# A change to a kernel

A Trainium2 kernel in Tile. Each change is traced through the code before it is run; then its result is given, and at the end why.

## The inputs

From the reference program:

~~~python
D_MODEL = 1024
BATCH = 1
SEQ = 256
DEPTH = 1
N_BRANCH = 4
BRANCH_W = D_MODEL // 2
DN_HEADS = 4
DN_DK = BRANCH_W // DN_HEADS
DN_DV = BRANCH_W // DN_HEADS
DN_CHUNK = 64
CONV_W = 4
GM_GROUPS = 4
GM_CH = BRANCH_W // GM_GROUPS
GM_CHUNK = 128
SW_HEADS = 8
SW_KV_HEADS = 2
SW_HD = BRANCH_W // SW_HEADS
SW_WINDOW = 128
SW_BLOCK = 128
MEM_LEN = 256
XM_HEADS = 4
XM_HD = BRANCH_W // XM_HEADS
EPS = 1e-6
NEG_INF = -1e30
IN_SPLITS = [
    3 * BRANCH_W,
    BRANCH_W,
    DN_HEADS,
    DN_HEADS,
    2 * BRANCH_W,
    BRANCH_W,
    SW_HEADS * SW_HD,
    SW_KV_HEADS * SW_HD,
    SW_KV_HEADS * SW_HD,
    BRANCH_W,
    XM_HEADS * XM_HD,
    BRANCH_W,
    N_BRANCH * D_MODEL,
]
D_IN = sum(IN_SPLITS)
DEPTH_2 = 2
N_MIXERS = 2
RMS_EPS = 1e-6
FFN_HIDDEN = 2816
Q_BLOCK = 128
NEG = -1e30
MLA_HEADS = 16
MLA_Q_LORA = 384
MLA_KV_LORA = 256
MLA_NOPE = 64
MLA_ROPE = 32
MLA_V = 64
ROPE_THETA = 10000.0
NSA_HEADS = 16
NSA_GROUPS = 4
NSA_QK = 64
NSA_V = 64
def setup_inputs(seed=0):
    out = dict(first_inputs(seed))
    for name, value in second_inputs(seed + 1).items():
        if name != "x":
            out[name + "_2"] = value
    return out
def setup_inputs(seed=0):
    import zlib
    import numpy as np
    out = dict(_drawn_inputs(seed))
    spreads = {}
    factors = {'norm_mem': 5.956,
     'sinks': 6.086,
     'ffn_norm_a_2': 8.0,
     'mix_norm_2': 8.0,
     'ffn_norm_b_2': 8.0,
     'final_norm_2': 32.648,
     'mla_q_norm_2': 8.0,
     'mla_kv_norm_2': 8.0,
     'nsa_cmp_pos_k_2': 22.44,
     'nsa_cmp_pos_v_2': 30.912,
     'rel_bias_2': 4.884}
    for name, (base, spread) in spreads.items():
        noise = np.random.default_rng([zlib.crc32(name.encode()), seed]).standard_normal(out[name].shape)
        drawn = base * np.exp(spread * noise) if base else spread * noise
        out[name] = __import__('jax').numpy.asarray(drawn.astype(out[name].dtype))
    for name, factor in factors.items():
        out[name] = (out[name] * factor).astype(out[name].dtype)
    return out
~~~

## The kernel

This version passes the check below. Parts that the changes do not touch are left out, as marked.

~~~python
import math
from contextlib import ExitStack
import numpy as np
import concourse.bass as bass
import concourse.tile as tile
from concourse import mybir
from concourse._compat import with_exitstack
F32 = mybir.dt.float32
F32R = mybir.dt.float32r
BF = mybir.dt.bfloat16
AF = mybir.ActivationFunctionType
OP = mybir.AluOpType
AX = mybir.AxisListType
P = 128
# ... lines 15 to 24 left out
def _const_table(names):
    at, cols = {}, []
    def put(name, a):
# ... lines 28 to 34 left out
        cols.append(a)
    i = np.arange(P)
    put("ident", np.eye(P))
    put("triu", i[:, None] <= i[None, :])
# ... lines 39 to 46 left out
    while b < P:
        same = (i[:, None] // (2 * b)) == (i[None, :] // (2 * b))
        lv.append(same & (i[:, None] % (2 * b) < b) & (i[None, :] % (2 * b) >= b))
# ... lines 50 to 66 left out
_TABLE, _AT = _const_table(("ident", "triu", "ones", "cos", "sin"))
_TABLE2, _AT2 = _const_table(("decay_mask", "zero", "causal", "slide_prev", "slide_own", "levels", "bucket"))
def bcast_rows(ap1d, n):
    return bass.AP(tensor=ap1d.tensor, offset=ap1d.offset, ap=[[0, P], [1, n]])
# ... lines 71 to 73 left out
def two_blocks_kernel(ctx: ExitStack, tc: tile.TileContext, a, cst_dram, cst2_dram, out):
    nc = tc.nc
    ve, sc, pe, gp = nc.vector, nc.scalar, nc.tensor, nc.gpsimd
    con = ctx.enter_context(tc.tile_pool(name="con", bufs=1))
# ... lines 78 to 81 left out
    dram = ctx.enter_context(tc.tile_pool(name="dram", bufs=1, space=bass.MemoryType.DRAM))
    def dbg(name, ap):
        if DEBUG is not None:
            d = nc.dram_tensor("dbg_" + name, [int(s) for s in ap.shape], F32, kind="ExternalOutput").ap()
            nc.sync.dma_start(d, ap)
            DEBUG.append("dbg_" + name)
    def acc():
        return psum.tile([P, 512], F32, name="acc", bufs=2)
    def tr():
        return psum.tile([P, 512], F32, name="tr", bufs=2)
# ... lines 92 to 106 left out
    pending, beside = [], []
    pace = [1]
    def drip():
        for _ in range(pace[0]):
            step()
    def step():
        f = pending.pop(0) if pending else None
        if f:
            f()
        elif beside:
            g = beside.pop(0)
            try:
                next(g)
                beside.append(g)
            except StopIteration:
                pass
    def idle(n):
        for _ in range(n):
            yield
    def flush():
        while pending:
            step()
    def launch(g):
        beside.append(g)
        return g
    def finish(g):
        while g in beside:
            step()
        flush()
    def until(cond):
        while not cond():
            assert pending or beside
# ... lines 139 to 147 left out
    def C(name, lo=0, hi=None):
        c0, c1 = _AT[name]
        return cst[:, c0 + lo:(c1 if hi is None else c0 + hi)]
    ident = C("ident")
# ... lines 152 to 173 left out
    def units(W, r0, nk, c0, n, far=False):
        per_unit = min(nk, 2048 // n)
        out_ = []
        for k0 in range(0, nk, per_unit):
            m = min(per_unit, nk - k0)
            h, l = unit(W, r0 + k0 * P, m, c0, n, far=far)
            out_.append([(h[:, k, :], l[:, k, :]) for k in range(m)])
        return out_
    def mm3(ps, ah, al, bh, bl, start, stop):
        pe.matmul(ps, ah, bh, start=start, stop=False)
        drip()
        pe.matmul(ps, ah, bl, start=False, stop=False)
        drip()
        pe.matmul(ps, al, bh, start=False, stop=stop)
# ... lines 188 to 202 left out
    class Product:
# ... lines 204 to 208 left out
        def run(self, t, u):
            k0 = sum(len(v) for v in self.us[:u])
            if t not in self.banks:
                self.banks[t] = [self.ps_of() for _ in self.segs]
# ... lines 213 to 236 left out
    def ts(x, nk, W, r0, c0, n, evac, ps_of=acc):
        pr = Product(x, nk, W, r0, c0, n, lambda t, g, p: evac(t, p), ps_of=ps_of)
        for t in range(2):
            for u in range(len(pr.us)):
                pr.run(t, u)
    def ws(x, nk, W, r0, c0, n, evac):
        w = 512 if nk <= 4 else 256
        for j0 in range(0, n, w):
            h, l = unit(W, r0, nk, c0 + j0, w)
            for j1 in range(0, w, 256):
                pv = acc().rearrange("p (j t) -> p j t", j=2)
                for j in range(2):
                    js = slice(j1 + j * P, j1 + (j + 1) * P)
                    for k in range(nk):
                        xh, xl = (v[:, k % v.shape[1], :] for v in x[k // x[0][0].shape[1]])
                        mm3(pv[:, j, :], h[:, k, js], l[:, k, js], xh, xl, k == 0, k == nk - 1)
                evac((j0 + j1) // P, 2, pv)
    def ws2(x, nk, W, r0, c0, n, into, evac=None, scale=None):
        w = 512 if nk <= 4 else 256
        for j0 in range(0, n, w):
            h, l = unit(W, r0, nk, c0 + j0, w)
            for j1 in range(0, w, 256):
                b = (j0 + j1) // P
                dst = into(b)
                for j in range(2):
                    js = slice(j1 + j * P, j1 + (j + 1) * P)
                    ps = acc()
                    for k in range(nk):
                        pair = x[k // x[0][0].shape[1]]
                        kk = k % pair[0].shape[1]
                        for part in ("hl" if k == 0 else "lh"):
                            if part == "h":
                                pe.matmul(ps, h[:, k, js], pair.both(kk), start=k == 0, stop=k == nk - 1)
                                drip()
                            else:
                                pe.matmul(ps[:, :T], l[:, k, js], pair[0][:, kk, :], start=False, stop=False)
                            drip()
                    d = dst[:, j, :]
                    if scale is None:
                        sc.copy(d, ps[:, T:])
                        ve.tensor_add(d, d, ps[:, :T])
                    else:
                        sc.activation(d, ps[:, T:], AF.Copy, scale=scale)
                        ve.scalar_tensor_tensor(d, ps[:, :T], scale, d, op0=OP.mult, op1=OP.add)
                if evac:
                    evac(b, 2, dst)
    def rstd(ss, eps, n=1):
        r = small.tile([P, n], F32, name=f"rstd{n}")
        gp.tensor_scalar(r, ss, eps, None, op0=OP.add)
        gp.tensor_tensor(r, r, nhalf[:, :n], op=OP.pow)
        return r
    def sumsq(src, dst, scale):
        n = src.shape[-1]
        junk = per.tile([P, 512], BF, name="junk", bufs=1)
        sc.activation(junk[:, :n], src, AF.Square, scale=scale, accum_out=dst)
    def rstd2(ss, eps):
        r = small.tile([P, 1], F32, name="rstd1")
        gp.tensor_scalar(r, ss[:, 0:1], ss[:, 1:2], eps, op0=OP.add, op1=OP.add)
        gp.tensor_tensor(r, r, nhalf[:, :1], op=OP.pow)
        return r
    def rstd_of(src, eps):
        ss = small.tile([P, 2], F32, name="ss2")
        for m in range(2):
# ... lines 300 to 313 stand in the diff
        per_pair = dst[0][0].shape[1]
        for b0 in range(0, nb, 4):
            w = min(4, nb - b0)
            def after(ps, b0=b0, w=w):
                pv = ps[:, :w * P].rearrange("p (b n) -> p b n", b=w)
                k = col0 + b0
                pair, k = dst[k // per_pair], k % per_pair
                h = pair[0][:, k:k + w, t * P:(t + 1) * P]
                l = pair[1][:, k:k + w, t * P:(t + 1) * P]
                sc.copy(h, pv)
                ve.tensor_sub(l, pv, f32(h))
            pending.extend(transposes(lambda b, b0=b0: src[:, (b0 + b) * P:(b0 + b + 1) * P], w, after))
        if wait is None:
            flush()
    def xpair():
        return [Pair(per.tile([P, 8, 2, T], F32R, name="xT", bufs=1))]
    def ypair():
        h = per.tile([P, 4, T], F32R, name="yTh", bufs=2)
        l = per.tile([P, 4, T], F32R, name="yTl", bufs=2)
        return (h, l)
    def gain(ap1d, n=D):
        g = per.tile([P, D], F32, name="gain", bufs=1)
        nc.sync.dma_start(g[:, :n], bcast_rows(ap1d, n))
        return g[:, :n]
    halves = [slice(0, 512), slice(512, 1024)]
    def norm_T(src, g, dst, t, wait=None):
        r = rstd_of([src[:, m] for m in halves], EPS)
        for i, m in enumerate(halves):
            xn = per.tile([P, 512], F32, name="xn", bufs=2)
            last = ve.scalar_tensor_tensor(xn, src[:, m], r, g[:, m], op0=OP.mult, op1=OP.mult)
            split_T(xn, 4, dst, t, 4 * i, wait if i == 0 or wait is None else 0)
        return last.ins
    class Normed:
        def __init__(self, ap1d):
            self.ap, self.x = ap1d, None
        def load(self):
            self.g = gain(self.ap)
        def __call__(self, t, lag=LAG_NORM):
            if self.x is None:
                self.x = xpair()
            flush()
            with tc.high_priority(offset=100):
                norm_T(res[:, t, :], self.g, self.x, t, lag)
    def silu2(dst, ps, ph):
        th = ph.tile([P, 512], F32, name="th", bufs=2)
        n = 1
        for s in ps.shape[1:]:
            n *= s
        thv = th[:, :n]
        if len(ps.shape) == 3:
            thv = thv.rearrange("p (a b) -> p a b", a=ps.shape[1])
        sc.activation(thv, ps, AF.Tanh, scale=0.5)
        ve.scalar_tensor_tensor(dst, thv, 1.0, ps, op0=OP.add, op1=OP.mult)
    def gelu2(dst, src, ph, w=512):
        n = src.shape[-1]
        q = ph.tile([P, w], F32, name="th", bufs=2)
        sc.activation(q[:, :n], src, AF.Square)
        ve.tensor_scalar(q[:, :n], q[:, :n], 0.044715, 1.0, op0=OP.mult, op1=OP.add)
        ve.tensor_mul(q[:, :n], q[:, :n], src)
        sc.activation(q[:, :n], q[:, :n], AF.Tanh, scale=math.sqrt(2.0 / math.pi))
        ve.scalar_tensor_tensor(dst, q[:, :n], 1.0, src, op0=OP.add, op1=OP.mult)
    identb = con.tile([P, P], BF)
    DECAY, CAUSAL, CAUSAL2, SLIDE = maskb[:, 0, :], maskb[:, 2, :], maskb[:, 1:3, :], maskb[:, 3:5, :]
    def attention(quads, mm, pool, evac, bufs=3, couples=(), twins=None):
        n = len(quads)
        pr, pT = {}, {}
        for i in range(n + 2):
# ... lines 381 to 387 stand in the diff
                def after(pt, i=i, nb=nb):
                    pT[i - 1] = pool.tile([P, 512], F32, name="pT", bufs=bufs)
                    evac(pT[i - 1][:, :nb * P], pt[:, :nb * P])
                pending.extend(transposes(lambda b: p[:, b * P:(b + 1) * P], nb, after))
                yield
            if i < n:
                while len(quads[i]) > 3 and not quads[i][3]():
                    yield
                if i not in pr:
# ... lines 397 to 408 stand in the diff
    def first(nxt):
        w_in = a["w_in"][0]
        px = ExitStack()
        ph = px.enter_context(tc.tile_pool(name="b1", bufs=1))
        mm, po = mixer_banks(px, ("mm", 2), ("po", 2))
        xT = xpair()
        def za_unit(k0, nk):
            h, l = unit(w_in, k0 * P, nk, 1536, 520, [slice(k, k + 1) for k in range(nk)])
            return [(h[:, k, :], l[:, k, :]) for k in range(nk)]
        psx = ExitStack()
        pst = psx.enter_context(tc.tile_pool(name="start", bufs=1))
        gain_pre = gain(a["norm_pre"][0])
        with tc.high_priority(offset=100):
            normed = norm_T(res[:, 0, :], gain_pre, xT, 0)
        with tc.issue_after(normed):
            us = [za_unit(0, 3)]
        nc.sync.dma_start(res[:, 1, :], a["x"][0, P:T, :])
        us += [za_unit(3, 3), za_unit(6, 2)]
        norm_T(res[:, 1, :], gain_pre, xT, 1, 16)
        nc.sync.dma_start(cst[:, P:], cst_dram[:, P:])
        ve.tensor_copy(identb, ident)
        mk = pst.tile([P, 5, P], F32)
        c0 = _AT2["decay_mask"][0]
        nc.sync.dma_start(mk, cst2_dram[:, c0:c0 + 5 * P].rearrange("p (m n) -> p m n", m=5))
        ve.tensor_copy(maskb, mk)
        psx.close()
        def hb(col):
            return col[:, :, None].to_broadcast([P, 4, P])
        def heads4(ap):
            return ap.rearrange("p (h n) -> p h n", h=4)
        y = {}
        def z_ws(name, c0):
            z = ph.tile([P, 4, T], F32, name="y_" + name)
            y[name] = z
            ws(xT, 8, w_in, 0, c0, 512, lambda j0, w, pv: silu2(z[:, j0:j0 + w, :], pv, ph))
        bl = ph.tile([P, 2, 8], F32)
        y["a"] = ph.tile([P, 2, 512], F32, name="y_a")
        def ev_za(t, g, p):
            if g == 0:
                silu2(y["a"][:, t, 0:256], p, ph)
            else:
                silu2(y["a"][:, t, 256:512], p[:, 0:256], ph)
                ve.tensor_copy(bl[:, t, :], p[:, 256:264])
        bk = iter((acc, acc, mm, mm))
        pr = Product(xT, 8, w_in, 0, 1536, 520, ev_za, segs=[(0, 256), (256, 520)], ps_of=lambda: next(bk)(), us=us)
        in_turns([(pr, u) for u in range(len(pr.us))])
        few = ph.tile([P, 104], F32)
        alog, dtb = few[:, 96:100], few[:, 100:104]
        nc.sync.dma_start(alog, bcast_rows(a["a_log"][0], 4))
        nc.sync.dma_start(dtb, bcast_rows(a["dt_bias"][0], 4))
        snk = ph.tile([P, 8], F32)
        nc.sync.dma_start(snk, bcast_rows(a["sinks"][0], 8))
        gmn = ph.tile([P, 512], F32)
        wsT = ph.tile([P, 4, P], F32)
        dnh = ph.tile([P, P], F32)
        cwT = ph.tile([P, 48], F32)
        spbT = ph.tile([P, 4], F32)
        with tc.tile_pool(name="b1_in", bufs=1) as pi:
            cw = pi.tile([48, P], F32)
            nc.sync.dma_start(cw, a["conv_w"][0].rearrange("k (j p) -> (k j) p", p=P))
            spb = pi.tile([4, P], F32)
            nc.sync.dma_start(spb, a["spatial_b"][0])
            dnn = pi.tile([P, P], F32)
            nc.sync.dma_start(dnn, bcast_rows(a["dn_norm"][0], P))
            spw = pi.tile([P, 4, P], F32)
            nc.sync.dma_start(spw, a["spatial_w"][0].rearrange("g p q -> p g q"))
            nc.sync.dma_start(gmn, bcast_rows(a["gm_norm"][0], 512))
            ps = tr()
            pe.transpose(ps[:, :48], cw, ident[:48, :48])
            ve.tensor_copy(cwT, ps[:, :48])
            ps = tr()
            pe.transpose(ps[:, :4], spb, ident[:4, :4])
            ve.tensor_copy(spbT, ps[:, :4])
            ps = tr()
            for g in range(4):
                pe.transpose(ps[:, g * P:(g + 1) * P], spw[:, g, :], ident)
            ve.tensor_mul(wsT, ps.rearrange("p (g n) -> p g n", g=4),
                          C("triu")[:, None, :].to_broadcast([P, 4, P]))
            ve.tensor_scalar(dnh, dnn, 0.5, None, op0=OP.mult)
        pdx = ExitStack()
        pd = pdx.enter_context(tc.tile_pool(name="dn", bufs=1))
        qk = pd.tile([P, 8, T], F32)
        v2 = pd.tile([P, 4, T], F32)
        pb = pdx.enter_context(tc.tile_pool(name="spatial", bufs=1))
        pc = pdx.enter_context(tc.tile_pool(name="conv", bufs=2))
        pi = pdx.enter_context(tc.tile_pool(name="inv", bufs=1))
        def mat(name, bufs=2):
            return pi.tile([P, 4, P], F32, name=name, bufs=bufs)
        def convolve(c):
            dst = v2 if c == 2 else qk[:, 4 * c:4 * c + 4]
            def ev(j0, w, pv):
                xpad = pc.tile([P, 2, T + 3], F32, name="xpad")
                gp.memset(xpad[:, :, 0:3], 0.0)
                with tc.high_priority(offset=400):
                    sc.copy(xpad[:, :, 3:3 + T], pv)
                for j in range(2):
                    ch = 4 * c + j0 + j
                    d = dst[:, j0 + j, :]
                    sc.activation(d, xpad[:, j, 0:T], AF.Copy, scale=cwT[:, ch:ch + 1])
                    for k in range(1, 4):
                        ve.scalar_tensor_tensor(d, xpad[:, j, k:k + T], cwT[:, 12 * k + ch:12 * k + ch + 1], d,
                                                op0=OP.mult, op1=OP.add)
                silu2(dst[:, j0:j0 + w, :], dst[:, j0:j0 + w, :], ph)
                if c < 2:
                    norms(c, j0)
            ws(xT, 8, w_in, 0, 512 * c, 512, ev)
        def norms(c, j0):
            sq = mat("Dm" if c else "Em").rearrange("p h n -> p (h n)")
            sc.activation(sq.rearrange("p (j t) -> p j t", j=2), qk[:, 4 * c + j0:4 * c + j0 + 2, :], AF.Square)
            box = []
            def one(i):
                if i == 0:
                    box.append(tr())
                pe.matmul(box[0][:, i:i + 1], sq[:, i * P:(i + 1) * P], C("ones", 0, 1), start=True, stop=True)
                if i == 3:
# ... lines 524 to 530 stand in the diff
        gcn = few[:, 72:80]
        egc, egc2, ks, ea = (few[:, 80 + 4 * i:84 + 4 * i] for i in range(4))
        q, k = qk[:, 0:4, :], qk[:, 4:8, :]
        E_of = {}
        def decays():
            sc.activation(be, bl[:, :, 0:4], AF.Tanh, scale=0.5)
            ve.tensor_scalar(be, be, 0.5, 0.5, op0=OP.mult, op1=OP.add)
            ve.tensor_add(u, bl[:, :, 4:8], dtb[:, None, :].to_broadcast([P, 2, 4]))
            ve.scalar_tensor_tensor(ab, u, -1.0, u, op0=OP.mult, op1=OP.max)
            sc.activation(ab, ab, AF.Exp, scale=-1.0)
            sc.activation(ab, ab, AF.Ln, bias=1.0)
            ve.scalar_tensor_tensor(u, u, 0.0, ab, op0=OP.max, op1=OP.add)
            sc.activation(ea, alog, AF.Exp)
            ve.scalar_tensor_tensor(gg, u, -1.0, ea[:, None, :].to_broadcast([P, 2, 4]), op0=OP.mult, op1=OP.mult)
            yield from idle(20)
            ps = tr()
            pe.matmul(ps[:, :8], C("triu"), gg.rearrange("p t h -> p (t h)"), start=True, stop=True)
            ve.tensor_scalar(gcn, ps[:, :8], -1.0, None, op0=OP.mult)
            sc.activation(egc, ps[:, 4:8], AF.Exp)
            ve.tensor_scalar(egc2, egc, 2.0, None, op0=OP.mult)
            dbg("gcn", gcn)
# ... lines 552 to 562 stand in the diff
                    sc.activation(E[:, h, :], ps[:, h * P:(h + 1) * P], AF.Exp, bias=gcn[:, 4 * t + h:4 * t + h + 1])
                if t == 0:
                    ve.tensor_add(ks, heads4(ps)[:, :, P - 1], gcn[:, 0:4])
# ... lines 566 to 574 stand in the diff
            lvl = pi.tile([P, 7 * P], BF)
            for i in (0, 3):
                w = (min(i + 4, 7) - i) * P
                lv = per.tile([P, 512], F32, name="xn", bufs=2)
                c0 = _AT2["levels"][0] + i * P
                nc.sync.dma_start(lv[:, :w], cst2_dram[:, c0:c0 + w])
                gp.tensor_copy(lvl[:, i * P:i * P + w], lv[:, :w])
            def level(n):
                return lvl[:, n * P:(n + 1) * P][:, None, :].to_broadcast([P, 4, P])
            AT, LT = [mat("At"), mat("At")], [mat("Lt"), mat("Lt")]
            ve.reciprocal(cc, ssq[:, 1])
            ve.tensor_mul(cc, cc, be)
            ve.tensor_scalar(hcc, cc, 0.5, None, op0=OP.mult)
            gp.tensor_tensor(inv_r.rearrange("p t h -> p (t h)"), ssq[:, 1].rearrange("p t h -> p (t h)"),
                             nhalf[:, 0:1].to_broadcast([P, 8]), op=OP.pow)
            ve.tensor_mul(inv_r, inv_r, ssq[:, 1])
            st = []
            for t in range(2):
                E = E_of[t]
                At, Lt = AT[t], LT[t]
# ... lines 595 to 603 stand in the diff
                                                op0=OP.mult, op1=OP.mult)
                Dm, Em = mat("Dm"), mat("Em")
                O = mat("Ob")
                ve.tensor_mul(O, Lt, level(0))
                ve.tensor_sub(Em, ident[:, None, :].to_broadcast([P, 4, P]), O)
                pending.extend(transposes(lambda h, Em=Em: Em[:, h, :], 4,
                                          lambda ps, Dm=Dm: ve.tensor_copy(Dm, heads4(ps))))
                st.append((Dm, Em))
            yield
            for lv in range(1, 7):
                b = 1 << lv
                Vs = []
                def first_half(ap):
                    return ap.rearrange("p h (m s c) -> p h m s c", s=2, c=b)[:, :, :, 0, :]
                def compact(ap):
                    return ap[:, 0:256].rearrange("p (h m c) -> p h m c", h=4, c=b)
                for t in range(2):
                    Dm, Em = st[t]
                    O = mat("Ob")
# ... lines 623 to 640 stand in the diff
                    yield
            while "v" not in convolved:
                yield
            vt = [mat("Lt"), mat("Lt")]
            kd = mat("V")
            for t in range(2):
                pending.extend(transposes(lambda h, t=t: v2[:, h, t * P:(t + 1) * P], 4,
                                          lambda ps, t=t: ve.tensor_mul(vt[t], heads4(ps), hb(inv_r[:, t, :]))))
            pending.extend(transposes(lambda h: k[:, h, 0:P], 4,
                                      lambda ps: ve.tensor_mul(kd, heads4(ps), hb(ks))))
            yield
            E0, E1 = st[0][1], st[1][1]
            U0 = mat("Ob")
            p = yield from per_head(lambda h: E0[:, h, :], lambda h: vt[0][:, h, :])
            ve.tensor_mul(U0, p, hb(hcc[:, 0, :]))
            yield
            S1 = mat("V")
            p = yield from per_head(lambda h: kd[:, h, :], lambda h: U0[:, h, :])
            sc.copy(S1, p)
            o0 = mat("Dm")
            p = yield from per_head(lambda h: AT[0][:, h, :], lambda h: U0[:, h, :])
            sc.copy(o0, p)
            yield
            U1 = mat("Ob")
            p = yield from per_head(lambda h: k[:, h, P:T], lambda h: S1[:, h, :])
            ve.tensor_mul(U1, p, hb(egc2))
            ve.tensor_sub(U1, vt[1], U1)
            yield
            V1 = mat("Ob")
            p = yield from per_head(lambda h: E1[:, h, :], lambda h: U1[:, h, :])
            ve.tensor_mul(V1, p, hb(hcc[:, 1, :]))
            o1 = mat("Dm")
            p = yield from per_head(lambda h: q[:, h, P:T], lambda h: S1[:, h, :])
            ve.tensor_mul(o1, p, hb(egc))
            yield
            p = yield from per_head(lambda h: AT[1][:, h, :], lambda h: V1[:, h, :])
            ve.tensor_add(o1, o1, p)
            yield
            for t, o in ((0, o0), (1, o1)):
                ss = small.tile([P, 4], F32, name="ss4")
                for h in range(4):
                    sumsq(o[:, h, :], ss[:, h:h + 1], 128.0 ** -0.5)
                ve.scalar_tensor_tensor(ss, ssq[:, 0, t, :], 128.0 * EPS, ss, op0=OP.mult, op1=OP.add)
                r = rstd(ss, 0.0, 4)
                yv = heads4(y["a"][:, t, :])
                ve.tensor_mul(o, o, hb(r))
                ve.tensor_mul(o, o, dnh[:, None, :].to_broadcast([P, 4, P]))
                ve.tensor_mul(yv, yv, o)
                yield
        convolved = set()
        dec = launch(decays())
        convolve(1)
        convolve(0)
        finish(dec)
        dn = launch(deltanet())
        pace[0] = 2
        convolve(2)
        convolved.add("v")
        y["b"] = ph.tile([P, 2, 512], F32, name="y_b")
        vn = pb.tile([P, 2, 512], F32)
        ts(xT, 8, w_in, 0, 2568, 512, lambda t, p: gelu2(vn[:, t, :], p, ph))
        ts(xT, 8, w_in, 0, 2056, 512, lambda t, p: gelu2(y["b"][:, t, :], p, ph))
        def spatial():
            for t in range(2):
                ss = small.tile([P, 1], F32, name="ss1")
                sumsq(vn[:, t, :], ss, 512.0 ** -0.5)
# ... lines 707 to 716 stand in the diff
                                            op0=OP.add, op1=OP.mult)
        sp = launch(spatial())
        z_ws("c", 4360)
        z_ws("m", 5384)
        def ev_zb(t, p):
            yb = y["b"][:, t, :]
            silu2(vn[:, t, :], p, ph)
            ve.scalar_tensor_tensor(yb, vn[:, t, :], 0.25, yb, op0=OP.mult, op1=OP.mult)
        finish(sp)
        ts(xT, 8, w_in, 0, 3080, 512, ev_zb)
        finish(dn)
        dbg("ya", y["a"])
        dbg("yb", y["b"])
        pdx.close()
        pace[0] = 2
        pb = px.enter_context(tc.tile_pool(name="attn1", bufs=1))
        qs = pb.tile([P, 4, T], F32)
        ksT = pb.tile([P, 2, 2, T], F32)
        gp.memset(ksT, 0.0)
        vs = pb.tile([P, 2, P], F32)
        mkT = pb.tile([P, 4, T], F32)
        mv = pb.tile([P, 2, 512], F32)
        xq = pb.tile([P, 4, T], F32)
        pqx = ExitStack()
        pq = pqx.enter_context(tc.tile_pool(name="mem", bufs=1))
        memx = pq.tile([P, 2, D], F32)
        for t in range(2):
            nc.sync.dma_start(memx[:, t, :], a["mem"][0, t * P:(t + 1) * P, :])
        g2 = gain(a["norm_mem"][0])
        mT = [ypair(), ypair()]
        norm_T(memx[:, 0, :], g2, mT, 0, 40)
        ws(xT, 8, w_in, 0, 3592, 512, lambda j0, w, pv: sc.copy(qs[:, j0:j0 + w, :], pv))
        norm_T(memx[:, 1, :], g2, mT, 1, 16)
        def ev_kv(t, p):
            kk = pb.tile([P, 2, 2, 64], F32, name="kk", bufs=2)
            sc.copy(kk, p[:, 0:P].rearrange("p (g n) -> p g n", g=2)[:, :, None, :].to_broadcast([P, 2, 2, 64]))
            sc.copy(vs[:, t, :], p[:, P:2 * P])
            pending.extend([None] * 6)
            def after(ps):
                for b in range(2):
                    bs = slice(64 * b, 64 * b + 64)
                    sc.copy(ksT[bs, :, b, t * P:(t + 1) * P], ps[bs, :T].rearrange("p (g n) -> p g n", g=2))
            pending.extend(transposes(lambda g: kk[:, g].rearrange("p a n -> p (a n)"), 2, after))
        ts(xT, 8, w_in, 0, 4104, 256, ev_kv)
        def scale_rows(p, nh, w, sm):
            rv = small.tile([P, 4], F32, name="rv4")
            ve.reciprocal(rv[:, :nh], sm[:, :nh])
            for i in range(nh):
                ve.tensor_scalar(p[:, i * w:(i + 1) * w], p[:, i * w:(i + 1) * w], rv[:, i:i + 1], None, op0=OP.mult)
        def gated(name, t, bank):
            yt = y[name][:, :, t * P:(t + 1) * P]
            ve.scalar_tensor_tensor(yt, heads4(bank), 0.5, yt, op0=OP.mult, op1=OP.mult)
        def sliding_quads():
            quads = []
            for t in range(2):
                nb = t + 1
                nh = 4 // nb
                w = nb * P
                box = {}
                for h0 in range(0, 8, nh):
                    def scores(s, t=t, w=w, nh=nh, h0=h0):
                        s = s.rearrange("p (i n) -> p i n", i=nh)
                        mask = SLIDE if t else CAUSAL
                        for i in range(0, nh, 2):
# ... lines 781 to 783 left out
                            for j in range(2):
                                pe.matmul(s[:, i + j, :], identb, mask, start=False, stop=j == 1)
# ... lines 786 to 801 left out
                    def values(pT, t=t, nb=nb, nh=nh, h0=h0, box=box):
                        if h0 == 0:
                            box[0] = po()
                        o = box[0]
                        for i0 in range(0, nh, 2):
                            k = (h0 + i0) // 2
                            kv = slice(64 * (k // 2), 64 * (k // 2) + 64)
                            for b in range(nb):
                                for j in range(2):
                                    pe.matmul(o[64 * j:64 * j + 64, k * P:(k + 1) * P], vs[:, b, kv],
                                              pT[:, ((i0 + j) * nb + b) * P:((i0 + j) * nb + b + 1) * P],
# ... lines 813 to 816 left out
                    quads.append((scores, softmax, values))
            return quads
# ... lines 819 to 826 left out
        def memory_quads():
            quads = []
            for t in range(2):
                box = {}
                for h0 in (0, 2):
# ... lines 832 to 844 left out
                    def values(pT, t=t, h0=h0, box=box):
                        if h0 == 0:
                            box[0] = po()
                        o = box[0]
                        for i in range(2):
                            h = h0 + i
                            for b in range(2):
                                pe.matmul(o[:, h * P:(h + 1) * P], mv[:, b, h * P:(h + 1) * P],
                                          pT[:, (i * 2 + b) * P:(i * 2 + b + 1) * P], start=b == 0, stop=b == 1)
# ... lines 854 to 856 left out
                    quads.append((scores, softmax, values))
            return quads
        memory = attention(memory_quads(), mm, pb, ve.tensor_copy, 2)
# ... lines 860 to 866 left out
        def split(src, dst):
            sc.copy(dst[0], src)
            ve.tensor_sub(dst[1], src, f32(dst[0]))
        for at, (br, name) in enumerate([(1, "b"), (2, "c"), (0, "a"), (3, "m")]):
# ... lines 871 to 881 left out
            for n in range(2):
# ... lines 883 to 885 left out
                if at == 3:
                    moT.append(ypair())
# ... lines 888 to 914 left out
        pr = Product(moT, 8, a["w_out"][0], 0, 0, D, ev, segs=[(0, 512), (512, 1024)], ps_of=lambda: next(banks)())
# ... lines 916 to 918 left out
    def ffn(i, which, xn, nxt, aside=None):
# ... lines 920 to 967 left out
        for c, (c0, n) in enumerate(chunks):
            hT = hidden(c0, n) if c else first_hidden(c0, n)
            if prev is not None and c < len(chunks) - 1:
# ... lines 971 to 974 left out
            elif prev is not None:
# ... lines 976 to 993 left out
    class AddOut:
# ... lines 995 to 997 left out
        def done(self, t, u, bank):
            w = bank.shape[1] // P
            pv = bank.rearrange("p (k n) -> p k n", k=w)
# ... lines 1001 to 1004 left out
        def __call__(self, banks, last):
# ... lines 1006 to 1011 left out
            pr = Product(self.oT, 8, self.W, 0, 0, D, ev, segs=[(0, 512), (512, 1024)], ps_of=lambda: next(b)(), us=us)
# ... lines 1013 to 1017 left out
    def mla(xn, nxt):
# ... lines 1019 to 1031 left out
        cos, sin = (C(s).rearrange("p (t n) -> p t n", t=2) for s in ("cos", "sin"))
# ... lines 1033 to 1039 left out
        def rope(x1, x2, o1, o2, t, nh):
            cb = cos[:, t, None, :].to_broadcast([P, nh, 16])
            sb = sin[:, t, None, :].to_broadcast([P, nh, 16])
# ... lines 1043 to 1061 left out
        pr = Product(xT, 8, w_in, 0, 0, 672, ev_in, segs=[(0, 384), (384, 672)], ps_of=lambda: next(b)())
# ... lines 1063 to 1067 left out
        def heads_T(src, dst, t, copy):
            pending.extend([None] * 4)
            pending.extend(transposes(
                lambda i: src[:, i, :], 4,
                lambda ps: copy(dst[:, :, t * P:(t + 1) * P], ps[:96].rearrange("p (h n) -> p h n", h=4)), 96))
        w_uk, w_uq = {}, {}
        def uk(c, t):
# ... lines 1075 to 1087 left out
            gp.tensor_copy(kc[:, :, 64:96], kr[:, t, None, :].to_broadcast([P, 4, 32]))
# ... lines 1089 to 1104 left out
        box = {}
        def quad(t, c, h0=0):
# ... lines 1107 to 1110 left out
            def scores(s):
                s = s.rearrange("p (i n) -> p i n", i=nh)
                for i in range(nh):
                    pe.matmul(s[:, i, :], qTs[c][:, h0 + i, t * P:(t + 1) * P], kTs[c][:, h0 + i, 0:w],
                              start=True, stop=False)
                    pe.matmul(s[:, i, :], identb, (CAUSAL2 if t else CAUSAL), start=False, stop=True)
# ... lines 1117 to 1129 left out
            def values(pT):
                if h0 == 0:
                    box[t, c] = po()
                ps = box[t, c]
                for i0 in range(0, nh, 2):
                    k = (h0 + i0) // 2
                    for b in range(nb):
                        for i in (i0, i0 + 1):
                            half = slice(64 * (i - i0), 64 * (i - i0) + 64)
                            pe.matmul(ps[half, k * P:(k + 1) * P], vts[c][:, b, h0 + i, :],
                                      pT[:, (i * nb + b) * P:(i * nb + b + 1) * P], start=b == 0, stop=b == nb - 1)
# ... lines 1141 to 1163 left out
    def rel_table():
        rx = ExitStack()
        pr = rx.enter_context(tc.tile_pool(name="rel", bufs=1))
# ... lines 1167 to 1171 left out
        ps = tr()
# ... lines 1173 to 1175 left out
        one = dram.tile([16, 384], F32)
        nc.sync.dma_start(one, vr)
        src = one[:, :]
        skew = dram.tile([P, 16, 384], F32)
        nc.sync.dma_start(skew, bass.AP(tensor=src.tensor, offset=src.offset, ap=[[0, P], [384, 16], [1, 384]]))
        rx.close()
        return skew
    def nsa(xn, nxt, skew):
# ... lines 1184 to 1186 left out
        twins = twin_banks(nx)
# ... lines 1188 to 1192 left out
        nc.sync.dma_start(Bt, bass.AP(tensor=sk.tensor, offset=sk.offset + 127, ap=[[16 * 384 - 1, P], [384, 16], [1, T]]))
# ... lines 1194 to 1203 left out
        pk = cx.enter_context(tc.tile_pool(name="cmp", bufs=1))
        c2s = [pk.tile([P, 4, T], F32, name=f"c2{i}") for i in range(2)]
        def ev_c(t, p):
            for which in range(2):
                kv_c = pk.tile([P, 4, 2, 64], F32, name="kv_c", bufs=2)
                sc.copy(kv_c, p[:, which * 256:(which + 1) * 256].rearrange("p (g n) -> p g n", g=4)[:, :, None, :]
                        .to_broadcast([P, 4, 2, 64]))
                def after(ps, c2=c2s[which]):
                    pv = ps.rearrange("p (g n) -> p g n", g=4)
                    sc.copy(c2[0:64, :, t * P:(t + 1) * P], pv[0:64])
                    if t == 0:
                        ve.tensor_copy(c2[64:128, :, 0:P - 1], pv[64:128, :, 1:P])
                    else:
                        ve.tensor_copy(c2[64:128, :, P - 1:T - 1], pv[64:128])
                pending.extend(transposes(lambda g, kv_c=kv_c: kv_c[:, g].rearrange("p a n -> p (a n)"), 4, after))
        vv["s"] = pn.tile([P, 2, 256], F32, name="vs")
        vv["w"] = pn.tile([P, 2, 256], F32, name="vw")
        def ev_keys(t, p, br):
            kk = pk.tile([P, 4, 2, 64], F32, name="kk", bufs=1)
            sc.copy(kk, p[:, 0:256].rearrange("p (g n) -> p g n", g=4)[:, :, None, :].to_broadcast([P, 4, 2, 64]))
            pending.extend([None] * 4)
            pending.extend(transposes(
# ... lines 1226 to 1237 left out
        early = twins()
        bs, bw = iter((acc, lambda: early[0])), iter((acc, lambda: early[1], wo1, po1))
        pr_s = Product(xT, 8, w_in, 0, 1536, 512, ev_s, ps_of=lambda: next(bs)())
        pr_w = Product(xT, 8, w_in, 0, 2048, 560, ev_w, segs=[(0, 256), (256, 560)], ps_of=lambda: next(bw)())
        in_turns([(pr_s, 0), (pr_s, 1), (pr_w, 0), (pr_w, 1), (pr_w, 2)])
        ts(xT, 8, w_in, 0, 1024, 512, ev_c)
        def compress():
            w2, posT = [], []
            for which in range(2):
                x = "kv"[which]
                w2.append(pk.tile([P, P], F32, name="w2" + x))
# ... lines 1249 to 1252 left out
                ps = tr()
                pe.transpose(ps[:, :16], pos, ident[:16, :16])
                posT.append(pk.tile([P, 16], F32, name="posT" + x))
                ve.tensor_copy(posT[which], ps[:, :16])
            yield from idle(4)
            hidden = po()
            for j0 in range(0, 16, 4):
                w1, fl = [], []
                for which in range(2):
                    x = "kv"[which]
                    w1.append(pk.tile([P, 4, P], F32, name="w1" + x, bufs=2))
# ... lines 1264 to 1266 left out
                    fl.append(f)
# ... lines 1268 to 1272 left out
                yield from idle(4)
# ... lines 1274 to 1283 left out
            yield from idle(16)
            ps = tr()
            pe.transpose(ps[:, :P], h2, ident)
# ... lines 1287 to 1290 left out
            ve.tensor_scalar(hd[:, :, :, 0:16],
                             ps[:, 64:P].rearrange("p (g n) -> p g n", g=4)[:, :, None, :].to_broadcast([P, 4, 4, 16]),
                             0.5, None, op0=OP.mult)
            yield from idle(8)
# ... lines 1295 to 1319 left out
        bank = {}
        def quad(t, hh, k, g, brs):
# ... lines 1322 to 1350 left out
            def values(pT):
                final = brs[-1] == 2 and g == 1 and k == 1
                region = slice((2 * g + k) * P, (2 * g + k + 1) * P)
                for x, bi in enumerate(brs):
                    for b in range(t + 1):
                        for i in range(2):
                            e = (i * n + x) * (t + 1) + b
                            pe.matmul(bank[t, hh][64 * i:64 * i + 64, region],
                                      vv[" sw"[bi]][:, b, (hh // 4 + g) * 64:(hh // 4 + g + 1) * 64],
                                      pT[:, e * P:(e + 1) * P],
                                      start=False, stop=final and x == n - 1 and b == t)
                        yield
                if final:
                    add_out.done(t, hh // 4, bank[t, hh])
                    done.add((t, hh))
            return scores, softmax, values, lambda: hh in ready
        def compressed(t, hh):
# ... lines 1368 to 1377 left out
            def softmax(s, p):
# ... lines 1379 to 1385 left out
                ve.tensor_sub(pcv, pcv, cm[:, :, None].to_broadcast([P, 8, nn]))
# ... lines 1387 to 1393 left out
                ve.tensor_mul(pcv, pcv, rv[:, :, None].to_broadcast([P, 8, nn]))
            def values(pT):
                bank[t, hh] = po()
                for g in range(2):
                    for k in range(2):
                        pe.matmul(bank[t, hh][:, (2 * g + k) * P:(2 * g + k + 1) * P],
                                  vbd[:, hh // 4 + g, k].rearrange("p a n -> p (a n)"), pT[:, g * P:(g + 1) * P],
# ... lines 1401 to 1403 left out
        def attend():
            quads, couples = [], set()
            for hh in (0, 8):
                for t in range(2):
                    quads.append(compressed(t, hh))
                    for brs in ([(1,), (2,)] if t else [(1, 2)]):
                        for g in range(2):
                            couples.add(len(quads))
                            quads += [quad(t, hh, k, g, brs) for k in range(2)]
            return attention(quads, None, pa, sc.copy, 4, couples, twins)
# ... lines 1414 to 1418 left out
        def twin(i):
            if not late:
                late.extend(twins())
# ... lines 1422 to 1448 left out
    ffn(0, "b", n2, n3, lambda: skew.append(rel_table()))
# ... lines 1450 to 1473 left out
def kernel(**inputs):
    from concourse.bass_utils import run_bass_kernel_spmd as _run
# ... lines 1476 to 1481 left out
~~~

## The check

Each version is built for the chip and then run in the instruction-level simulator with its race detector on. The run must end, and the outputs must be finite and agree with the reference within bounds. A version can fail by a data race, a semaphore race, a deadlock, NaN or inf, wrong values, a read of memory that it has not written, or a refusal by the build. The simulator fills memory that was never written with NaN and refuses most reads of bytes that still belong to an earlier tile. Tile gives a tile its slot at its first write; tiles of one tag take their slots in the order in which the code first writes them, while other ready work may be reordered; a deadlock over slots is found when the kernel is built.

## Change 1, to the kernel above

~~~diff
--- before.py
+++ after.py
@@ -300,14 +300,12 @@
             sumsq(src[m], ss[:, m:m + 1], 1.0 / 32.0)
         return rstd2(ss, eps)
     def transposes(src, n, after, m=P):
-        box = []
-        def one(b):
-            if b == 0:
-                box.append(tr())
-            pe.transpose(box[0][:m, b * P:(b + 1) * P], src(b), ident)
-            if b == n - 1:
-                after(box[0])
-        return [lambda b=b: one(b) for b in range(n)]
+        def all_():
+            bank = tr()
+            for b in range(n):
+                pe.transpose(bank[:m, b * P:(b + 1) * P], src(b), ident)
+            after(bank)
+        return [lambda: None] * (n - 1) + [all_]
     def split_T(src, nb, dst, t, col0=0, wait=None):
         if wait is not None:
             pending.extend([None] * wait)
@@ -381,7 +379,10 @@
             if 2 <= i:
                 while i - 2 not in pT:
                     yield
-                yield from quads[i - 2][2](pT.pop(i - 2))
+                yield from idle(3)
+                for _ in quads[i - 2][2](pT.pop(i - 2)):
+                    pass
+                yield
             if 1 <= i <= n:
                 p = pr.pop(i - 1)
                 nb = quads[i - 1][4] if len(quads[i - 1]) > 4 else 4
@@ -397,12 +398,11 @@
                     group = (i, i + 1) if i in couples else (i,)
                     banks = twins()[:len(group)] if twins else [mm()]
                     turns = zip(*[quads[g][0](s) for g, s in zip(group, banks)])
-                    while True:
-                        with tc.high_priority(offset=60 if twins else 0):
-                            more = next(turns, None)
-                        if more is None:
-                            break
-                        yield
+                    yield from idle(1)
+                    with tc.high_priority(offset=60 if twins else 0):
+                        for _ in turns:
+                            pass
+                    yield
                     for g, s in zip(group, banks):
                         pr[g] = pool.tile([P, 512], F32, name="pr", bufs=bufs)
                         quads[g][1](s, pr[g])
@@ -524,7 +524,7 @@
                     ve.tensor_scalar(ssq[:, c, :, j0:j0 + 2], box[0][:, 0:4].rearrange("p (j t) -> p t j", j=2),
                                      4.0 * EPS, None, op0=OP.add)
             pending.extend([None] * 8)
-            pending.extend([lambda i=i: one(i) for i in range(4)])
+            pending.extend([lambda: None] * 3 + [lambda: [one(i) for i in range(4)]])
         ssq = few[:, 0:16].rearrange("p (c t h) -> p c t h", c=2, t=2)
         be, cc, hcc, inv_r, gg, u, ab = (few[:, 16 + 8 * i:24 + 8 * i].rearrange("p (t h) -> p t h", t=2)
                                          for i in range(7))
@@ -552,11 +552,12 @@
             yield from idle(20)
             for t in range(2):
                 ps = po()
+                yield from idle(3)
+                pe.matmul(heads4(ps), identb, DECAY[:, None, :].to_broadcast([P, 4, P]), start=True, stop=False)
                 for h in range(4):
-                    o = ps[:, h * P:(h + 1) * P]
-                    pe.matmul(o, gg[:, t, h:h + 1].to_broadcast([P, P]), C("triu"), start=True, stop=False)
-                    pe.matmul(o, identb, DECAY, start=False, stop=True)
-                    yield
+                    pe.matmul(ps[:, h * P:(h + 1) * P], gg[:, t, h:h + 1].to_broadcast([P, P]), C("triu"),
+                              start=False, stop=h == 3)
+                yield
                 E = mat("V")
                 E_of[t] = E
                 for h in range(4):
@@ -566,9 +567,10 @@
                     sc.activation(ks, ks, AF.Exp)
         def per_head(lhs, rhs):
             p = po()
+            yield from idle(3)
             for h in range(4):
                 pe.matmul(p[:, h * P:(h + 1) * P], lhs(h), rhs(h), start=True, stop=True)
-                yield
+            yield
             return heads4(p)
         def deltanet():
             yield from idle(20)
@@ -595,9 +597,10 @@
                 sl = slice(t * P, (t + 1) * P)
                 for h0 in (0, 2):
                     pv = mm().rearrange("p (h m n) -> p h m n", h=2, m=2)
+                    yield
                     for h in (h0, h0 + 1):
                         pe.matmul(pv[:, h - h0], k[:, h, sl], qk[:, h:h + 5:4, sl], start=True, stop=True)
-                        yield
+                    yield
                     ve.tensor_mul(At[:, h0:h0 + 2], pv[:, :, 0, :], E[:, h0:h0 + 2])
                     for h in (h0, h0 + 1):
                         ve.scalar_tensor_tensor(Lt[:, h], pv[:, h - h0, 1, :], cc[:, t, h:h + 1], E[:, h],
@@ -623,18 +626,20 @@
                     ve.tensor_mul(O, LT[t], level(lv))
                     p = po()
                     pv, dv = compact(p), first_half(Dm)
+                    yield from idle(3)
                     for h in range(4):
                         pe.matmul(pv[:, h], O[:, h, :], dv[:, h], start=True, stop=True)
-                        yield
+                    yield
                     V = pi.tile([P, 4, 64], F32, name="Vc", bufs=2)
                     sc.copy(V.rearrange("p h n -> p (h n)"), p[:, 0:256])
                     Vs.append(V)
                 for t in range(2):
                     Dm, Em = st[t]
                     p = po()
+                    yield from idle(3)
                     for h in range(4):
                         pe.matmul(p[:, h * 64:(h + 1) * 64], Em[:, h, :], Vs[t][:, h, :], start=True, stop=True)
-                        yield
+                    yield
                     ve.tensor_sub(first_half(Dm), first_half(Dm), compact(p))
                     pending.extend(transposes(lambda h, Dm=Dm: Dm[:, h, :], 4,
                                               lambda ps, Em=Em: sc.copy(Em, heads4(ps))))
@@ -707,10 +712,11 @@
                 r = rstd(ss, 4.0 * EPS)
                 ve.scalar_tensor_tensor(vn[:, t, :], vn[:, t, :], r, gmn, op0=OP.mult, op1=OP.mult)
                 ps = mm()
+                yield from idle(3)
                 for g in range(4):
                     gs = slice(g * P, (g + 1) * P)
                     pe.matmul(ps[:, gs], wsT[:, g, :], vn[:, t, gs], start=True, stop=True)
-                    yield
+                yield
                 for g in range(4):
                     yb = y["b"][:, t, g * P:(g + 1) * P]
                     ve.scalar_tensor_tensor(yb, ps[:, g * P:(g + 1) * P], spbT[:, g:g + 1], yb,
~~~

### Trace

1. Hunks in order.
 - `transposes`: one entry that takes `tr()`, does n transposes and calls `after`, preceded by n-1 `lambda: None`. Touches tag `tr` (2 banks) and `pending`.
 - `attention` values: `idle(3)`, then the whole values generator drained, then one yield. Touches `pT` and the po banks.
 - `attention` scores: banks taken, `idle(1)`, `turns` drained inside one `high_priority`, one yield. Touches mm or twin banks.
 - `norms`: 3 no-ops, then all four `one(i)`. Touches `tr`, `sq`, `ssq`.
 - `decays`: one matmul of DECAY broadcast over 4 heads with start, then four `gg` matmuls with start=False. Touches one po bank.
 - `per_head`, the two level loops: po tile, `idle(3)`, four matmuls, yield.
 - `deltanet` first loop: mm tile, yield, two matmuls, yield.
 - `spatial`: mm tile, `idle(3)`, four matmuls, yield.

2. `transposes`. Does the padding change who runs when? `step` does `f = pending.pop(0)`; `if f: f()`, else a beside generator advances. `lambda: None` is truthy, so it uses a step without resuming a generator, exactly as a real transpose did. With None there, a generator would have run early. For n=4 the entries are 4 before and after, and `after` runs in entry 4 in both. For n=2 (`ev_kv`) entry 2 in both. n=1 gives an empty list plus `[all_]`, also right.

3. Source lifetimes. Transposes 0 to 2 move later, to the position of transpose 3. The source tile's last read in code order is therefore where it was. For `xn` (bufs=2), both tiles of `norm_T(res[:, 1, :], ..., 16)` are last read at the same pending positions, so a third `xn` meets the same releases.

4. Late binding. `lambda b: p[:, b * P:(b + 1) * P]` reads the generator's variable `p`. Could `p` be rebound before the entry runs? At i=1 `p = pr.pop(0)`; at i=2 the code first stays in `while i - 2 not in pT: yield` with key 0, which only `after` sets, and `after` follows the last transpose. At i=n+1 the pop of pr[n-1] is likewise preceded by pT[n-1-...]: the key awaited there is n-1, while the entry just finished belongs to n-1.

5. Correction to step 4: at iteration i the key awaited is i-2 and the transposes queued at iteration i-1 set key (i-1)-1 = i-2. So each rebinding waits for the previous entry. At i=n+1 the awaited key is n-1, and its setter was queued at i=n; the pop is guarded by `1 <= i <= n` and does not occur. Closed. In `deltanet`, `Em=Em`, `Dm=Dm`, `t=t` are bound as defaults; `k` and `v2` are not rebound.

6. In-place sources. `transposes(lambda h, Dm=Dm: Dm[:, h, :], 4, ...)` reads Dm after `ve.tensor_sub(first_half(Dm), ...)`. The generator yields; it may resume only on a None or an empty queue. While `dn` is live the printed main code is `convolve(2)` (no `norms`, since c<2 fails), `ts` and `ws` with `gelu2`/`silu2`, none of which adds a None. So the four entries drain before the next level reads Em. Same as the old ordering at entry 4.

7. Values in `attention`. `pT.pop(i - 2)` is evaluated after `idle(3)`. Key present? The while loop proved it, and nobody else pops it. Draining the generator drops its inner yields. Could an inner yield be a wait for another generator, giving an endless loop? The printed bodies (sliding, memory, mla, nsa) hold only matmuls and, in nsa, `yield` after the pair, then `add_out.done` and `done.add`. The tails of several are left out; nothing printed waits. Readiness is tested outside, by `quads[i][3]()`.

8. Buffers in flight. pT[i-1] is created by `after`, queued after the values of i-2 have been emitted in iteration i. With memory's bufs=2, pT[0] is consumed at i=2 before pT[1]... the entry for pT[1] is queued at i=2 after those values. No extra live tile arises. The po accumulator of a `box` spans quads as before; memory has h0=0 and 2, opening at 0 and ending after 2, one at a time per generator.

9. Scores. `turns = zip(...)` builds generators lazily; no matmul precedes `idle(1)`. First write is then after one yield. Could a foreign tile of the tag take the slot? A slot is given at the first write, and each tile's matmuls are now emitted in one run, followed one yield later by its softmax. zip's stopping rule is unchanged: the old `next(turns, None)` stopped at the same exhaustion, since each tuple, even `(None,)`, is not None. `twin_banks` and the condition under which the final product takes `late` are left out, so the one-yield shift there cannot be examined.

10. `norms`. `[one(i) for i in range(4)]` has its own i; `one(0)` appends `tr()`, `one(3)` reads `box[0]`. `sq` is last read at its old entry. Four starts in one bank: each clears the bits, never the data (the Trainium skill, PSUM page), and no column accumulates, so 0:4 hold their values.

11. `decays`. Is `heads4(ps)` with DECAY[:, None, :] broadcast legal? Output [128, 4, 128] = 512 fp32 = 2048 bytes, one bank; the moving operand is 512 columns, the stated maximum, with a step of 0 in a free dim. identb is bf16 [128,128] and maskb bf16, the same pair as before. identb and maskb are written by `ve.tensor_copy` in `first` before `launch(decays())`.

12. Accumulation. start=True on the DECAY matmul clears and then sets the bits of all 512 columns on four quadrants. Then h=0 writes 0:128 with start=False: bits set, so it adds; h=1, 2 and 3 the same. No second start clears another group. Had each `gg` matmul kept start=True, the mask would be overwritten; the printed line has `start=False`. Each element is mask + cumulative gate, the same two terms in the other order: fp32 0+x or a large negative plus x, both unchanged in effect.

13. Stop flag. Only h=3 has stop. Are heads 0 to 2 then read in an open group? The PSUM page says `last_mm` has no observable effect on hardware. In nsa `values`, regions other than the final one end with `stop=False` and `add_out.done` takes the whole bank. The readers here (E, ks) depend on the writes of the same bank tile, so they wait for the matmuls, which complete in program order.

14. `per_head` and level loops. Old: matmuls at yields 0, 1, 2, 3, return after the fourth yield. New: all at 3, return after the fourth. The last read of O, Vs, U0, S1 is where it was; `V`, `Ob`, `Dm` tags (bufs=2) see equal order. `dv` is taken before the idle and names the same tile.

15. mm shared by `deltanet` and `spatial`: pv is made, one yield, two matmuls, yield, reads. Spatial: ps made, three yields, four matmuls, yield, reads. At most one open mm tile each, two slots. The unwritten tile holds no slot during idle. The generators do not wait on each other's tiles, so no cycle.

16. Weighing. No printed change drops a dependency or breaks an accumulation. The riskiest new access is the bank-wide DECAY start followed by four partial adds; it closes on `start=False` for every `gg` matmul, emitted after the 512-column write. Residual risk lies in unseen twin-bank conditions and unseen tails of scores and values. The forecast is that the version passes.

Verdict before the run: it passes the check (chance of passing: 88 in 100).

### Result

The version passed the check. It also gave the right result on a Trainium2 chip.

## Why change 1 passed

A near version read memory that it had not written, or went out of bounds:

~~~text
RuntimeError: Attempt to read data for sbuf tensor V_1183 (id: 137) accessed memory that's potentially conflicting with
  - V_425 (line 496, id: 57)
~~~

From that version to this one:

~~~diff
--- before.py
+++ after.py
@@ -306,5 +306,5 @@
                 pe.transpose(bank[:m, b * P:(b + 1) * P], src(b), ident)
             after(bank)
-        return [None] * (n - 1) + [all_]
+        return [lambda: None] * (n - 1) + [all_]
     def split_T(src, nb, dst, t, col0=0, wait=None):
         if wait is not None:
@@ -525,5 +525,5 @@
                                      4.0 * EPS, None, op0=OP.add)
             pending.extend([None] * 8)
-            pending.extend([None] * 3 + [lambda: [one(i) for i in range(4)]])
+            pending.extend([lambda: None] * 3 + [lambda: [one(i) for i in range(4)]])
         ssq = few[:, 0:16].rearrange("p (c t h) -> p c t h", c=2, t=2)
         be, cc, hcc, inv_r, gg, u, ab = (few[:, 16 + 8 * i:24 + 8 * i].rearrange("p (t h) -> p t h", t=2)
~~~

The easiest place to break is the padding in `transposes`. `step` does `f = pending.pop(0) if pending else None`, and only a false `f` lets `elif beside:` resume a generator. `lambda: None` is truthy, so each pad uses up a step and resumes nothing, as a real transpose did. This rule comes from the code.

The near version pads with `None`. In `deltanet`, the three groups queued before `yield` make 12 entries, 9 of them `None`; `kd = mat("V")` is written only by the twelfth. If `dn` alone takes those resumes, resumes 1 to 3 pass the first `idle(3)`, 4 issues the E0 matmuls, 5 forms U0, and 6 to 8 pass the second `idle(3)`. The ninth, at entry 11, issues `lambda h: kd[:, h, :]` before entry 12 writes `kd`. That fits the message: a read through one `V` tile of bytes conflicting with an earlier `V` tile. The pair is likely `kd` and an `E = mat("V")` from `decays`; the message gives only V_1183 and V_425. In the passing version the queue drains to its `after` before `deltanet` resumes.

The trace in hindsight. Step 2 decided it: `lambda: None` "uses a step without resuming a generator". Step 6 applied this to Em but never named `kd`, the likely victim in the near run.

Step 4 is false in "At i=n+1 the pop of pr[n-1] is likewise preceded": `if 1 <= i <= n` makes that pop happen at i=n. Step 5 corrects it.

Steps 7 and 9 rested partly on left-out tails of values and on `twin_banks`; the pass settles those doubts for the simulator, and the separate chip run gave the right result. Step 12's "0+x or a large negative" guesses at mask values that are not printed; the `start=False` argument does not need them.

To carry over. When queued work is batched behind padding entries, check whether the dispatcher treats a pad as work or as leave to resume a generator. Then count the resumes between queueing the producer and the generator's first read of its tile.
